# A change to a kernel

A Trainium2 kernel in raw Bass. Each change is traced through the code before it is run; then its result is given, and at the end why.

## The inputs

From the reference program:

~~~python
D_MODEL = 1024
BATCH = 1
SEQ = 256
DEPTH = 2
N_MIXERS = 2
N_REC_LAYERS = (DEPTH + 1) // 2
N_ATT_LAYERS = DEPTH // 2
EPS = 1e-6
D_RNN = D_MODEL
RG_BLOCKS = 4
RG_BW = D_RNN // RG_BLOCKS
CONV_W = 4
RG_C = 8.0
H_ATT = 16
D_QK = 64
D_V = 64
D_LAT = 128
H_IDX = 8
D_IDX = 64
TOPK_MAX = 256
Q_BLOCK = 128
ATT_SCALE = D_QK ** -0.5
IDX_W_SCALE = (H_IDX ** -0.5) * (D_IDX ** -0.5)
ATT_IN_SPLITS = [H_ATT * D_QK,
                 H_ATT * D_QK + D_LAT,
                 H_ATT * D_QK + D_LAT + H_IDX * D_IDX,
                 H_ATT * D_QK + D_LAT + H_IDX * D_IDX + D_IDX]
ATT_IN_DIM = ATT_IN_SPLITS[-1] + H_IDX
NUM_BUCKETS = 32
MAX_DISTANCE = 128
MAX_EXACT = NUM_BUCKETS // 2
D_FF = 4 * D_MODEL
DEPTH_2 = 1
GRID_W = 64
CTX_LEN = 256
D_BRANCH = D_MODEL // 2
NA_HEAD_DIM = 64
NA_HEADS = D_BRANCH // NA_HEAD_DIM
WIN_ROWS = 8
WIN_COLS = 16
Q_COLS = 16
BAND_COLS = min(Q_COLS + WIN_COLS, GRID_W)
SHORT_CONV_W = 3
CONF_CONV_W = 31
N_BRANCH = 3
NEG_INF = -1e30
def setup_inputs(seed=0):
    out = dict(first_inputs(seed))
    for name, value in second_inputs(seed + 1).items():
        if name != "x":
            out[name + "_2"] = value
    return out
def setup_inputs(seed=0):
    import zlib
    import numpy as np
    out = dict(_drawn_inputs(seed))
    spreads = {}
    factors = {'rec_b_a': 8.0,
     'rec_b_x': 8.0,
     'att_kv_norm_g': 7.488,
     'ctx_2': 2.742,
     'q_norm_g_2': 8.0,
     'k_norm_g_2': 8.0,
     'rpb_2': 52.912,
     'conv_conf_b_2': 8.0,
     'ln_conf_g_2': 5.851,
     'ln_conf_b_2': 25.811}
    for name, (base, spread) in spreads.items():
        noise = np.random.default_rng([zlib.crc32(name.encode()), seed]).standard_normal(out[name].shape)
        drawn = base * np.exp(spread * noise) if base else spread * noise
        out[name] = __import__('jax').numpy.asarray(drawn.astype(out[name].dtype))
    for name, factor in factors.items():
        out[name] = (out[name] * factor).astype(out[name].dtype)
    return out
~~~

## The kernel

This version passes the check below. Parts that the changes do not touch are left out, as marked.

~~~python
from contextlib import ExitStack
import numpy as np
import concourse.bass as bass
from concourse import mybir
ADA_AT = [[], [], [0, 1, 2, 3], [4, 5, 6, 7], [8, 9, 10, 11]]
def plan():
    p = []
    p += [("B", "w_ada_2", 0, 256 * j) for j in ADA_AT[0]]
    p += [("B", "rec_w_in", 0, 1024 + 256 * j) for j in range(4)]
    p += [("R", "rec", 0, half) for half in range(2)]
    p += [("B", "rec_w_in", 0, 256 * j) for j in range(4)]
    p += [("D", "rec_w_out", 0, j) for j in range(4)]
    p += [("B", "w_ada_2", 0, 256 * j) for j in ADA_AT[2]]
    for layer in range(2):
# ... lines 15 to 19 left out
        if layer == 0:
            p += [("B", "w_ada_2", 0, 256 * j) for j in ADA_AT[3]]
            p += [("C", "att_w_in", 0, j) for j in (0, 1)]
# ... lines 23 to 26 left out
    p += [("Q", "w_in_2", 4 * i, 512 * c) for c in (1, 2, 0) for i in (0, 1)]
# ... lines 28 to 32 left out
    for br, name in ((1, "w_out_b_2"), (0, "w_out_a_2"), (2, "w_out_c_2")):
        if br == 2:
            p += [("B", "w_in_2", 0, 5120 + 256 * i) for i in (0, 1)]
        for n in (0, 1):
            p.append(("Q", name, 0, 512 * n))
            p += [("B", "w_in_2", 0, 5632 + 1024 * br + 512 * n + 256 * i) for i in (0, 1)]
    p += [("D", "w_o_2", 0, j) for j in range(4)]
    return p
WIDTH = {"B": 2048, "D": 2048, "Q": 2048, "C": 1056, "R": 2048}
COLS = {}
def columns():
# ... lines 44 to 50 stand in the diff
    ):
        out[name] = at
        at += n
    out["end"] = at
    return out
# ... lines 56 to 58 left out
        if isinstance(a, (list, tuple)):
            out += flat(a)
        elif a is not None:
            out.append(a)
    return out
# ... lines 64 to 69 stand in the diff
        self.eng, self.fn, self.after, self.cost, self.dma = eng, fn, flat(after), cost, dma
        self.ways = {eng: (fn, cost)}
        self.first, self.second = eng, None
        if other is not None:
            self.second = other[0]
            self.ways[other[0]] = other[1:]
        self.name, self.prio, self.table = name, prio, table
        self.signals = False
        self.value = 0
class Ring:
    def __init__(self, items):
        self.items, self.n, self.free = list(items), 0, {}
    def take(self):
        i = self.items[self.n % len(self.items)]
        self.n += 1
        return i, self.free.get(i, [])
    def give(self, i, *handles):
        self.free[i] = flat(handles)
# ... lines 88 to 92 left out
class Queues:
# ... lines 94 to 96 left out
    def add(self, eng, fn, after=(), cost=100, dma=None, name="", prio=0, table=None,
            other=None):
        op = Op(eng, fn, after, cost, dma, name, prio + self.bias, table, other)
        self.ops.append(op)
        return op
    def order(self, rounds=8):
        ops = self.ops
        for i, o in enumerate(ops):
# ... lines 105 to 109 left out
        for _ in range(rounds):
# ... lines 111 to 123 left out
    def tails(self, chain):
        state, order = {}, []
        for root in self.ops:
            if root in state:
                continue
            stack = [(root, 0)]
# ... lines 130 to 145 left out
    def pass_(self, chain):
# ... lines 147 to 151 left out
        free = {e: 0.0 for e in queues}
# ... lines 153 to 158 left out
        for _ in range(len(ops)):
# ... lines 160 to 169 left out
            if o.second is not None:
                f2 = max(free[o.second], o.at) + o.ways[o.second][1]
                if f2 + SWAP < t + o.ways[e][1]:
                    o.eng = e = o.second
                    t = max(free[e], o.at)
# ... lines 175 to 180 left out
            if e == "sp":
                free[e] = t + 60
                bus = max(t, bus) + cost
                o.end = bus + 2000
            else:
                free[e] = o.end = t + cost
# ... lines 187 to 193 left out
    def number(self, queues, sems):
# ... lines 195 to 199 left out
        for e, q in queues.items():
            for o in q:
                if o.dma is not None:
                    o.sem = o.dma
                    count[o.dma] = count.get(o.dma, 0) + 16
                    o.value = count[o.dma]
# ... lines 206 to 210 left out
    def write(self, e, engine, queue, sems):
        seen = {}
        for o in queue:
# ... lines 214 to 219 left out
                if seen.get(s, 0) < v:
                    engine.wait_ge(sems[s], v)
                    seen[s] = v
            last = o.fn(engine)
            if o.dma is not None:
# ... lines 225 to 231 stand in the diff
    PLAN = plan()
    Q = Queues()
    NRAW, NW = 3, 4
    base = [(nc.sbuf_base + 63) // 64 * 64]
    def sb(name, shape, dt=F32, at=None):
# ... lines 237 to 243 left out
    RAW = sb("RAW", [128, NRAW, 2048])
    WH = sb("WH", [128, NW, 2048], F32R)
# ... lines 246 to 250 left out
    XBh = sb("XBh", [128, 8, 256], F32R)
    XBl = sb("XBl", [128, 8, 256], F32R)
    CP = sb("CP", [128, C["end"]])
# ... lines 254 to 272 left out
    (SC, AR, ADA, CS, AB), arena = area(arena, [
        ("SC", [128, 8, 128], F32R), ("AR", [128, 256], F32), ("ADA", [128, 24, 2], F32),
        ("CS", [128, 2, 16], F32), ("AB", [128, 2, 8], F32)])
# ... lines 276 to 280 left out
    def cc(name, i=0, n=1):
        return CP[:, C[name] + i:C[name] + i + n]
    def dve(fn, after, n, kind="tt", **k):
        per = {"tt": 1.04, "cp": 0.52, "ts": 0.52, "stt": 1.04}[kind]
        fixed = {"tt": 70, "cp": 70, "ts": 130, "stt": 130}[kind]
        return Q.add("dve", fn, after, fixed + per * n, **k)
    def act(fn, after, n, ptr=False, **k):
        return Q.add("act", fn, after, 60 + 0.85 * n + (93 if ptr else 0), **k)
    def pool(fn, after, n, **k):
        return Q.add("pool", fn, after, 150 + 2.1 * n, **k)
    def pe(fn, after, cost, **k):
        return Q.add("pe", fn, after, cost, **k)
    def dma(dst, src, after, sem, nbytes, **k):
        return Q.add("sp", lambda e: e.dma_start(dst, src), after, nbytes / 360.0, dma=sem, **k)
    dma_sems = []
    def dsem(name):
        dma_sems.append(name)
        return name
    stack = ExitStack()
    PS = [stack.enter_context(nc.psum_tensor(f"ps{i}", [128, 512], F32)) for i in range(8)]
    free = {i: [] for i in range(8)}
    nh = dve(lambda e: e.memset(NH[:, :], -0.5), [], 8)
    ld_x = [dma(X[:, t, :], x[t * 128:(t + 1) * 128, :], [], dsem(f"x{t}"), 1 << 19, prio=1e8 - t * 2e7) for t in range(2)]
    ld_id = dma(CP[:, 0:128], cp[:, 0:128], [], dsem("id"), 1 << 16, prio=0.9e8)
    ld_rest = dma(CP[:, 128:C["end"]], cp[:, 128:C["end"]], [], dsem("cp"), 512 * (C["end"] - 128))
    ld_cp = [ld_id, ld_rest]
    gring = Ring([0, 1])
    gsems = [dsem("g0"), dsem("g1")]
    def load_g(i):
        s, fr = gring.take()
        return s, dma(GB[:, s, :], gb[i], fr, gsems[s], 1 << 19, prio=0 if i else 0.5e8)
    rsems = [dsem(f"raw{i}") for i in range(NRAW)]
# ... lines 313 to 315 left out
    def chunk(kind, name=None, parts=True):
# ... lines 317 to 324 left out
        ld = dma(RAW[:, r, 0:width], src, wring["read"].get(i - NRAW, []), rsems[r], 512 * width, name=f"ld{i}")
# ... lines 326 to 335 left out
        for a in range(2):
            h = width // 2
            sl = slice(a * h, (a + 1) * h)
            hi = act(lambda e, sl=sl: e.copy(WH[:, s, sl], RAW[:, r, sl]), [ld, rel], h, name=f"hi{i}",
# ... lines 340 to 356 left out
        last = None
# ... lines 358 to 376 left out
        last = after
# ... lines 378 to 416 left out
    def copyhl(dst, srcap, src_f, after, n, war=(), psum=False):
        dh, dl = dst
        hi = act(lambda e: e.copy(dh, srcap), [after, war], n,
# ... lines 420 to 425 left out
    def square_sum(src, n, scale, after, out=None):
# ... lines 427 to 439 left out
    def transposes(src, after):
        b, fr = tring.take()
        o = pe(lambda e: [e.transpose(PS[b][:, q * 128:(q + 1) * 128], src[:, q * 128:(q + 1) * 128], cc("id", 0, 128))
                          for q in range(4)][-1], [after, fr, ld_id], 436, name="tr")
        return b, o
    def norm_to(xt, g, g_ld, xready, war, kdeps):
        xh, xl = xt
        used = []
        for t in range(2):
            acc, sq = [], []
            for n in range(2):
                a, o = square_sum(X[:, t, n * 512:(n + 1) * 512], 512, 1.0 / 32, [xready[t][n]])
# ... lines 452 to 455 left out
            for n in range(2):
                sl = slice(n * 512, (n + 1) * 512)
                o = dve(lambda e, sl=sl, t=t, r=r: e.scalar_tensor_tensor(
                    out=XN[:, t, sl], in0=X[:, t, sl], scalar=r, in1=GB[:, g, sl], op0=ALU.mult, op1=ALU.mult),
                    [p, g_ld, xready[t][n], xnfree[t]], 512, "stt")
# ... lines 461 to 471 left out
    def residual(last):
        out = [[None, None], [None, None]]
        for t in range(2):
            for n in range(2):
                b = 2 * t + n
                o = dve(lambda e, t=t, n=n, b=b: e.tensor_tensor(
                    X[:, t, n * 512:(n + 1) * 512], PS[b][:, :], X[:, t, n * 512:(n + 1) * 512], ALU.add),
                    [last[b]], 512)
                free[b] = [o]
                out[t][n] = o
        return out
    XA, XB = (XAh, XAl), (XBh, XBl)
    def kd():
        return {k: [] for k in range(8)}
    def finish(handles):
        so = dsem("out")
        for t in range(2):
            dma(out[t * 128:(t + 1) * 128, :], X[:, t, :], handles, so, 1 << 19, name="out")
    bring = {"r": Ring([0, 1, 2, 3, 4, 5, 6, 7])}
    def put(b, *handles):
        free[b] = flat(handles)
        if b > 5:
            tring.give(b, handles)
    def take():
# ... lines 496 to 501 stand in the diff
    a1 = act(lambda e: e.activation(TH, CV, AF.Tanh, scale=0.5), [ld_cp], 16, table="exp")
    a2 = dve(lambda e: e.scalar_tensor_tensor(out=SV, in0=TH, scalar=1.0, in1=CV, op0=ALU.add, op1=ALU.mult), [a1], 16)
    a2 = dve(lambda e: e.tensor_scalar(SV, SV, 0.5, None, ALU.mult), [a2], 16)
# ... lines 505 to 517 stand in the diff
        o = None
        for half in range(2):
            def fn(e, half=half):
                for k in range(4 * half, 4 * half + 4):
                    h, l = passes(c, k * 256, 256)
                    e.matmul(PS[b][:, 0:256], SC[:, k, :], h, start=k == 0, stop=False)
                    last = e.matmul(PS[b][:, 0:256], SC[:, k, :], l, start=False, stop=k == 7)
# ... lines 525 to 542 stand in the diff
    (XR, XC, RT, IT, STn, AT), _ = area(arena, [
        ("XR", [128, 8, 260], F32), ("XC", [128, 8, 256], F32),
        ("RT", [128, 4, 512], F32), ("IT", [128, 4, 512], F32), ("STn", [128, 4, 512], F32),
        ("AT", [128, 4, 512], F32)])
    LM = stat(16 * 5)
# ... lines 548 to 553 left out
    o1 = small(lambda e: e.tensor_scalar(NL, cc("lam", 0, 8), -1.0, None, ALU.mult), ld_cp)
    o2 = small(lambda e: e.tensor_tensor(AL, NL, cc("lam", 0, 8), ALU.max), o1)
    o3 = act(lambda e: e.activation(EX, AL, AF.Exp, scale=-1.0), [o2], 8, table="exp")
    o4 = small(lambda e: e.tensor_scalar(DN, EX, 2.0, None, ALU.add), o3)
# ... lines 558 to 560 left out
    o8 = small(lambda e: e.tensor_scalar(PO, Z2, 1.0 / 17, 1.0 / 15, ALU.mult, ALU.add), o7)
    for d in (13, 11, 9, 7, 5, 3, 1):
        o8 = small(lambda e: e.tensor_tensor(PO, PO, Z2, ALU.mult), o8)
        o8 = small(lambda e, d=d: e.tensor_scalar(PO, PO, 1.0 / d, None, ALU.add), o8)
# ... lines 565 to 567 left out
    o11 = small(lambda e: e.tensor_tensor(SP, SP, PO, ALU.add), o9, o10)
# ... lines 569 to 575 left out
    def xr_chunk(j):
        c = chunk("B", "rec_w_in")
        b, fr = take()
        last = bchunk(c, XA, b, kda, fr)
        release(c, last)
        use_a.append(last)
        ev = act(lambda e: e.copy(XR[:, 2 * j:2 * j + 2, 3:259], PS[b][:, :].rearrange("p (c s) -> p c s", c=2)),
                 [last], 512, name="xr")
        put(b, ev)
        for ch in (2 * j, 2 * j + 1):
            o = act(lambda e, ch=ch: e.activation(XC[:, ch, :], XR[:, ch, 0:256], AF.Identity, scale=cc("cw", ch), bias=cc("cb", ch)),
                    [ev, zero, ld_cp], 256, True)
            for k in range(1, 4):
                o = dve(lambda e, ch=ch, k=k: e.scalar_tensor_tensor(
                    out=XC[:, ch, :], in0=XR[:, ch, k:k + 256], scalar=cc("cw", 8 * k + ch), in1=XC[:, ch, :],
                    op0=ALU.mult, op1=ALU.add), [o, ev], 256, "stt")
# ... lines 592 to 597 left out
    for half in range(2):
        c = chunk("R", parts=False)
        rel = []
        for bi in range(2):
            blk = 2 * half + bi
            ri_use[blk] = []
            for which in range(2):
# ... lines 605 to 617 left out
                sig[blk, which] = [act(lambda e, b=b, m=m, dst=dst, bn=bn, blk=blk: e.activation(
                    dst[:, blk, m * 256:(m + 1) * 256], PS[b][:, m * 256:(m + 1) * 256], AF.Sigmoid,
                    bias=cc(bn, 2 * blk + m)), [last, c8_ready, ld_cp], 256, True, table="sig", name="sig") for m in range(2)]
                put(b, sig[blk, which])
# ... lines 622 to 635 left out
    for blk in range(4):
        q = act(lambda e, blk=blk: e.activation(RT[:, blk, :], AT[:, blk, :], AF.Square), [ex[blk], sig[blk, 2]], 512)
        v = dve(lambda e, blk=blk: e.scalar_tensor_tensor(
            out=STn[:, blk, :], in0=RT[:, blk, :], scalar=1.0, in1=STn[:, blk, :], op0=ALU.add, op1=ALU.mult), [q], 512, "stt")
# ... lines 640 to 642 left out
        scans[blk] = [dve(lambda e, blk=blk, m=m: e.tensor_tensor_scan(
            XR[:, 2 * blk + m, 0:256], AT[:, blk, m * 256:(m + 1) * 256], IT[:, blk, m * 256:(m + 1) * 256], 0.0,
            ALU.mult, ALU.add), [u, ex[blk]], 256) for m in range(2)]
    rec_end = []
    for j in range(4):
        c = chunk("B", "rec_w_in")
        b, fr = take()
        last = bchunk(c, XA, b, kda, fr)
# ... lines 651 to 655 left out
        put(b, o)
        y = dve(lambda e, sl=sl: e.tensor_tensor(XC[:, sl, :], XR[:, sl, 0:256], XC[:, sl, :], ALU.mult), [scans[j], o], 512)
        hl = copyhl((XBh[:, sl, :], XBl[:, sl, :]), XC[:, sl, :], XC[:, sl, :], [y], 512)
        kdy[2 * j] = kdy[2 * j + 1] = hl
        rec_end.append(hl)
    bring["r"] = Ring([0, 1, 2, 3, 4, 5])
    g1 = load_g(1)
    last = {}
    dchunks([chunk("D", "rec_w_out"), chunk("D", "rec_w_out")], [0, 2], XB, kdy, True, False, last, False)
# ... lines 665 to 673 stand in the diff
        (HTh, HTl, RL, SQ), end = area(arena, [
            (f"HTh{layer}", [128, 3, 512], F32R), (f"HTl{layer}", [128, 3, 512], F32R),
            (f"RL{layer}", [128, 2, 512], F32), (f"SQ{layer}", [128, 2, 512], F32)])
        ring = Ring([0, 1, 2])
        ring.free = {i: arena_war for i in range(3)}
        tr = Ring([0, 1])
        tr.free = {i: arena_war for i in range(2)}
        ub = Ring([4, 5])
        use = []
        last = {}
        held = []
        def up(j):
            c = chunk("B", "mlp_w_up")
            b, _ = ub.take()
            o = bchunk(c, XA, b, kda, free[b])
# ... lines 689 to 693 left out
            free[b] = [r]
# ... lines 695 to 700 left out
        def down(js, hs, first, lastone):
            cs = [chunk("D", "mlp_w_down") for _ in js]
# ... lines 703 to 706 left out
            else:
                use2 = {c.i: [] for c in cs}
                for t in range(2):
                    for n in range(2):
                        b = 2 * t + n
                        for q, c in enumerate(cs):
# ... lines 713 to 722 left out
            if during is not None:
                during(j, end, arena_war)
        down([14, 15], held[14:16], False, True)
        return last, use
    for j in ADA_AT[2]:
# ... lines 728 to 736 stand in the diff
    g2 = load_g(2)
    kda = kd()
    norm_to(XA, g2[0], g2[1], xready, use_a2, kda)
    (QT, QI, KI, CT, CN, UK, UV, KC, SCO, RLh, MS, BI, BM, LG, PT, QL, OL), _ = area(arena, [
        ("QT", [128, 8, 256], F32), ("QI", [128, 4, 256], F32), ("KI", [128, 256], F32), ("CT", [128, 256], F32),
# ... lines 742 to 746 left out
    ld_uk = dma(UK[:, :], uk, ar, dsem("uk"), 1 << 19)
    ld_uv = dma(UV[:, :], uv, ar, dsem("uv"), 1 << 19)
    cs = [chunk("C"), chunk("C")]
    rel = []
    kc = []
    for t in range(2):
        b, fr = take()
        items = [(cs[k // 4], (k % 4) // 2, (k % 4) * 264, k) for k in range(8)]
        o = aform(items, XA, t, b, 264, kda, [fr], True, True)
        rel.append(o)
        ev = act(lambda e, b=b, t=t: e.copy(KC[:, t, :], PS[b][:, 0:264]), [o, ar], 264)
        put(b, ev)
# ... lines 759 to 763 left out
    for t in range(2):
        acc, sq = square_sum(KC[:, t, 128:256], 128, 1.0, [kc[t]])
        r, p = rstd([acc], 1.0 / 128, [sq])
        o = dve(lambda e, t=t, r=r: e.scalar_tensor_tensor(
            out=CN[:, t, :], in0=KC[:, t, 128:256], scalar=r, in1=cc("gkv", 0, 128), op0=ALU.mult, op1=ALU.mult),
# ... lines 769 to 771 left out
        def two(e, b=b, t=t):
            e.transpose(PS[b][:, 0:128], KC[:, t, 0:128], cc("id", 0, 128))
            return e.transpose(PS[b][:, 128:256], CN[:, t, :], cc("id", 0, 128))
        tr = pe(two, [kc[t], o, fr], 220, name="tr")
        e1 = act(lambda e, b=b, t=t: e.copy(KI[:, t * 128:(t + 1) * 128], PS[b][:, 0:128]), [tr, ar], 128)
        e2 = act(lambda e, b=b, t=t: e.copy(CT[:, t * 128:(t + 1) * 128], PS[b][:, 128:256]), [tr, ar], 128)
# ... lines 778 to 780 left out
        wi.append((wt, dve(lambda e, wt=wt, t=t: e.tensor_scalar(wt, KC[:, t, 256:264], (8 ** -0.5) * (64 ** -0.5), None, ALU.mult),
                           [kc[t]], 8)))
    def proj(dst, j):
        c = chunk("B", "att_w_in")
        b, fr = take()
        o = bchunk(c, XA, b, kda, fr)
        release(c, o)
        use_d.append(o)
        ev = act(lambda e: e.copy(dst[:, 2 * j:2 * j + 2, :], PS[b][:, :].rearrange("p (m q) -> p m q", m=2)), [o, ar], 512)
# ... lines 790 to 822 left out
        o = dve(lambda e, a1=a1: e.tensor_tensor(SCO[:, a1 - 128:a1], SCO[:, a1 - 128:a1], cc("cmask", 0, 128), ALU.add),
                [sprev[t], ld_cp], 128)
# ... lines 825 to 832 left out
    bisems = [dsem(f"bi{i}") for i in range(4)]
# ... lines 834 to 839 left out
    def head(h):
        m, hp = h // 2, 64 * (h % 2)
        i, fr = biring.take()
        ld = dma(BI[:, i, :], dbias[h], [fr, ar], bisems[i], 1 << 17)
# ... lines 844 to 867 left out
        for t, (a0, a1) in enumerate(spans):
            nm = stat()
            v = dve(lambda e, a0=a0, a1=a1, nm=nm: e.tensor_tensor_reduce(
                LG[:, g, a0:a1], PS[b2][:, a0:a1], BM[:, j, a0:a1], -1.0, 3e38, ALU.add, ALU.min, nm),
# ... lines 872 to 876 left out
        put(b2, adds)
        bmring.give(j, adds)
        rr = dve(lambda e: e.reciprocal(rc, sums), exs, 2)
        for t, (a0, a1) in enumerate(spans):
            norm.append(dve(lambda e, a0=a0, a1=a1, t=t: e.tensor_scalar(
                LG[:, g, a0:a1], LG[:, g, a0:a1], rc[:, t:t + 1], None, ALU.mult), [rr], a1 - a0, "ts"))
        tb, fr = tring.take()
        def trp(e):
            for n in range(3):
                last = e.transpose(PS[tb][:, n * 128:(n + 1) * 128], LG[:, g, n * 128:(n + 1) * 128], cc("id", 0, 128))
# ... lines 887 to 890 left out
        ev = act(lambda e: e.copy(PT[:, pt, :], PS[tb][:, 0:384]), [tr, fr, ar], 384)
# ... lines 892 to 896 left out
        o = pe(pv, [ev, cn, free[b3]], 650)
        ptring.give(pt, o)
        ol, fr = olring.take()
        oe = act(lambda e: e.copy(OL[:, ol, :], PS[b3][:, 0:256]), [o, fr, ar], 256)
        put(b3, oe)
        if h % 4 == 0:
            bo = otring.take()[0]
            ot["b"], ot["free"], ot["os"] = bo, free[bo], []
        bo = ot["b"]
        col = 256 * ((h % 4) // 2)
        o = pe(lambda e: e.matmul(PS[bo][hp:hp + 64, col:col + 256], UV[:, h * 64:(h + 1) * 64], OL[:, ol, :], start=True, stop=True),
               [oe, ld_uv, ot["free"]], 432)
        olring.give(ol, o)
        ot["os"].append(o)
        if h % 4 == 3:
            k = h // 4 * 2
            src = PS[bo][:, :].rearrange("p (k q) -> p k q", k=2)
            hl = copyhl((XBh[:, k:k + 2, :], XBl[:, k:k + 2, :]), src, src, ot["os"], 512, war_xb, True)
            put(bo, hl)
# ... lines 916 to 918 left out
        heads.append(head(h))
    att_end = heads[-4:]
    g3 = load_g(3)
    last = {}
    dchunks([chunk("D", "att_w_o"), chunk("D", "att_w_o")], [0, 2], XB, kdo, True, False, last, False)
# ... lines 924 to 932 stand in the diff
        out=AB[:, wch, :], in0=ADA[:, 8:16, wch], scalar=1.0, in1=cc("g2", 0, 8), op0=ALU.add, op1=ALU.mult),
        [ada_done[j] for j in range(8)], 8) for wch in range(2)]
    shift_ready = [ada_done[j] for j in range(4)]
    kdc = kd()
    def modulated(xt, t, n, tr, b, wch, war, tile, tile_free, kdeps):
        xh, xl = xt
        es = []
        for q4 in range(4):
            k = 4 * n + q4
            es.append(act(lambda e, q4=q4, k=k: e.activation(
                tile[:, q4 * 128:(q4 + 1) * 128], PS[b][:, q4 * 128:(q4 + 1) * 128], AF.Identity,
                bias=ADA[:, k, wch:wch + 1], scale=AB[:, wch, k:k + 1]), [tr, ab, shift_ready, tile_free], 128, True))
# ... lines 945 to 947 left out
        hi = dve(lambda e: e.tensor_copy(dh, src), [es, war], 512, "cp")
        lo = dve(lambda e: e.tensor_tensor(dl, src, dh.bitcast(F32), ALU.subtract), [hi, war], 512)
        for k in range(4 * n, 4 * n + 4):
            kdeps[k].append([hi, lo])
        return [hi, lo]
    tile_ring = Ring([0, 1])
    ctx_end = []
    def during(j, end, war):
# ... lines 956 to 958 left out
        Q.bias = CB
        (CX, TB), _ = area(end, [("CX%d" % t, [128, 1024], F32), ("TB%d" % t, [128, 2, 512], F32)])
        ld = dma(CX[:, :], ctx[t * 128:(t + 1) * 128, :], [war, ctx_end], dsem(f"ctx{t}"), 1 << 19)
# ... lines 962 to 967 left out
        for n in range(2):
# ... lines 969 to 971 left out
            i, fr = tile_ring.take()
            o = modulated(XB, t, n, tr, b, 1, use_b, TB[:, i, :], [fr, war], kdc)
            tile_ring.give(i, o)
            ctx_end.append([o, tr])
        Q.bias = 0
# ... lines 977 to 985 stand in the diff
        ("TT", [128, 3, 512], F32), ("NB", [128, 2, 512], F32)])
    (QQ, KT, VV, LG2, P2), _ = area(at, [
        ("QQ", [128, 4, 256], F32), ("KT", [128, 4, 512], F32), ("VV", [128, 4, 512], F32),
        ("LG2", [128, 2, 512], F32), ("P2", [128, 4, 256], F32)])
    (GT, MAC, MTh, MTl), _ = area(at, [
# ... lines 991 to 993 left out
    ttring.free = {i: flat(ar) for i in range(3)}
    kda = kd()
    x1 = [None, None]
    for t in range(2):
        acc, sq = [], []
        for n in range(2):
            a, o = square_sum(X[:, t, n * 512:(n + 1) * 512], 512, 1.0 / 32, [xready[t][n]])
# ... lines 1001 to 1004 left out
        for n in range(2):
            sl = slice(n * 512, (n + 1) * 512)
            o = dve(lambda e, sl=sl, t=t, r=r: e.scalar_tensor_tensor(
                out=X[:, t, sl], in0=X[:, t, sl], scalar=r, in1=GB[:, g4[0], sl], op0=ALU.mult, op1=ALU.mult),
                [p, g4[1], xready[t]], 512, "stt")
# ... lines 1010 to 1013 left out
        x1[t] = used
        r, p = rstd(acc, None, sq)
        trs = []
        for n in range(2):
            sl = slice(n * 512, (n + 1) * 512)
            v = dve(lambda e, sl=sl, t=t, r=r: e.tensor_scalar(XN[:, t, sl], X[:, t, sl], r, None, ALU.mult),
                    [p, used, xnfree[t]], 512, "ts")
            b, tr = transposes(XN[:, t, sl], [v])
            trs.append(tr)
            i, fr = ttring.take()
            o = modulated(XA, t, n, tr, b, 0, use_a3, TT[:, i, :], fr, kda)
# ... lines 1025 to 1043 stand in the diff
    kt_done, vv_done, qq_done = [], {}, []
    def tokens(cs, xt, kdeps, t):
        b, fr = take()
        items = [(cs[k // 4], (k % 4) // 2, (k % 4) * 512, k) for k in range(8)]
        return b, aform(items, xt, t, b, 512, kdeps, [fr], True, True)
    def headnorm(b, o, dst, gcol, g_ready):
# ... lines 1050 to 1053 left out
        v = dve(lambda e: e.tensor_reduce(ss, tl.rearrange("p (h d) -> p h d", h=8), AX.X, ALU.add), [sq], 512)
        v2 = dve(lambda e: e.tensor_scalar(ss, ss, 1.0 / 64, 1e-6, ALU.mult, ALU.add), [v], 8)
# ... lines 1056 to 1058 left out
        put(b, v)
# ... lines 1060 to 1065 left out
    def value(b, o, s):
        e1 = act(lambda e: e.copy(VV[:, s, :], PS[b][:, :]), [o, ar], 512)
        put(b, e1)
        vv_done[s] = e1
    ck = [chunk("Q", "w_in_2"), chunk("Q", "w_in_2")]
    cv = [chunk("Q", "w_in_2"), chunk("Q", "w_in_2")]
    rk, rv = [], []
    for xt, kdeps, base_s in ((XB, kdc, 2), (XA, kda, 0)):
        for t in range(2):
# ... lines 1075 to 1077 left out
            kt_done.append(headnorm(b, o, KT[:, :, s * 128:(s + 1) * 128], cc("kg"), ld_cp))
# ... lines 1079 to 1088 left out
    cq = [chunk("Q", "w_in_2"), chunk("Q", "w_in_2")]
    rq = []
    for t in range(2):
        b, o = tokens(cq, XA, kda, t)
        rq.append(o)
        qq_done.append(headnorm(b, o, QQ[:, :, t * 128:(t + 1) * 128], qg, qg_ready))
# ... lines 1095 to 1102 left out
    YB, YC = [(XBh[:, 4 * z:4 * z + 4, :], XBl[:, 4 * z:4 * z + 4, :]) for z in range(2)]
# ... lines 1104 to 1150 left out
    nbsem = [dsem("nb0"), dsem("nb1")]
    zpad = [dve(lambda e, i=i: e.memset(NB[:, i, 256:512], 0.0), [ar], 256) for i in range(2)]
    nbring = Ring([0, 1])
    nbring.free = {0: flat(ar), 1: flat(ar)}
# ... lines 1155 to 1157 left out
    lring.free = {0: flat(ar), 1: flat(ar)}
    abring = Ring([4, 5])
    yaf = {"b": None}
    ya_done = {}
    def nahead(h):
        m, hp = h // 2, 64 * (h % 2)
        evs = []
        for t in range(2):
            nb, fr = nbring.take()
            ld = dma(NB[:, nb, 0:256], nbias[h, t], [fr], nbsem[nb], 1 << 17)
# ... lines 1168 to 1226 left out
    yb_done, yc_done = {}, {}
# ... lines 1228 to 1238 left out
        yb_done[j] = hl
        return hl
    def conformer():
        cz = []
        for j in range(2):
            b, o = zchunk()
            gate_use.append(o)
            cz.append(silu2(b, o, two(AZ, j), [ya_done[2 * j], ya_done[2 * j + 1]]))
        b, fr = take()
        def mean(e):
            for c4 in range(4):
                last = e.matmul(PS[b][:, 0:256], cc("ones", 0, 128), UU[:, c4, :], start=c4 == 0, stop=c4 == 3)
            return last
        o = pe(mean, [[conv_u[c4] for c4 in range(4)], fr, ld_cp], 1728)
# ... lines 1253 to 1258 left out
        def var(e):
            for t in range(2):
                for c4 in range(4):
                    at = (c4 % 2) * 256 + t * 128
                    last = e.matmul(PS[b][:, 256 + 2 * t:258 + 2 * t], CV2[:, c4 // 2, at:at + 128], cc("ones", 0, 2),
# ... lines 1264 to 1267 left out
        v = dve(lambda e: e.tensor_scalar(ve, PS[b][:, 256:260].rearrange("p (t o) -> p t o", o=2)[:, :, 0], 1e-6, None, ALU.add), [o2], 2)
        p = pool(lambda e: e.tensor_tensor(rs, ve, NH[:, 0:2], ALU.pow), [v, nh], 2, name="pow")
        dg = [dve(lambda e, t=t: e.tensor_scalar(CV2[:, 0, t * 128:(t + 1) * 128], cc("id", 0, 128), rs[:, t:t + 1], 512.0,
                                                 ALU.mult, ALU.mult), [p], 128, "ts") for t in range(2)]
        lnv = []
        o3 = pe(lambda e: e.matmul(PS[b][:, 256:512], cc("ones", 0, 128), CV2[:, 0, 0:256], start=True, stop=True), [dg], 432)
        for j in range(2):
# ... lines 1275 to 1278 left out
            put(b, lnv)
            ns = [dve(lambda e, ch=ch: e.tensor_scalar(UU[:, ch, :], UU[:, ch, :], cc("lg", ch), cc("lb", ch), ALU.mult, ALU.add),
# ... lines 1281 to 1283 left out
            v = dve(lambda e, j=j, i=i: e.scalar_tensor_tensor(out=two(UU, j), in0=TT[:, i, :], scalar=1.0, in1=two(UU, j),
                                                               op0=ALU.add, op1=ALU.mult), [a], 512, "stt")
            ttring.give(i, v)
            v = dve(lambda e, j=j: e.scalar_tensor_tensor(out=two(UU, j), in0=two(UU, j), scalar=0.25, in1=two(AZ, j),
                                                          op0=ALU.mult, op1=ALU.mult), [v, cz[j]], 512, "stt")
            yc_done[j] = copyhl((two(YC[0], j), two(YC[1], j)), two(UU, j), two(UU, j), [v], 512, ctx_used)
# ... lines 1290 to 1292 left out
    shortconv(1)
    nahead(2)
    shortgate(0)
    nahead(3)
    yb_last = shortgate(1)
# ... lines 1298 to 1320 stand in the diff
    mt_done = kd()
    def branch(br, name, ys, ydone, first, lastone):
        yh, yl = ys
        for n in range(2):
            c = chunk("Q", name)
            rel = []
            for i2 in range(2):
# ... lines 1328 to 1337 left out
                put(bg, th)
                q = 2 * n + i2
                if first:
                    v = dve(lambda e, i=i, b=b, q=q: e.scalar_tensor_tensor(
                        out=two(MAC, q), in0=TT[:, i, :], scalar=1.0, in1=PS[b][:, :], op0=ALU.add, op1=ALU.mult),
                        [th, last, mac_over], 512, "stt")
                    put(b, v)
                else:
                    v = dve(lambda e, i=i, b=b: e.scalar_tensor_tensor(
                        out=TT[:, i, :], in0=TT[:, i, :], scalar=1.0, in1=PS[b][:, :], op0=ALU.add, op1=ALU.mult),
                        [th, last], 512, "stt")
                    put(b, v)
                    v = dve(lambda e, i=i, q=q: e.tensor_tensor(two(MAC, q), two(MAC, q), TT[:, i, :], ALU.add), [v, mac[q]], 512)
# ... lines 1351 to 1359 left out
    branch(1, "w_out_b_2", YB, yb_done, True, False)
    branch(0, "w_out_a_2", (YAh, YAl), ya_done, False, False)
    conformer()
    branch(2, "w_out_c_2", YC, yc_done, False, True)
    gt = []
    for n in range(2):
        i, fr = ttring.take()
        dg = [dve(lambda e, q4=q4, i=i, n=n: e.tensor_scalar(
            TT[:, i, q4 * 128:(q4 + 1) * 128], cc("id", 0, 128), ADA[:, 16 + 4 * n + q4, 0:1], None, ALU.mult),
            [fr, ld_cp, [ada_done[j] for j in range(8, 12)]], 128, "ts") for q4 in range(4)]
        b, fr = take()
        o = pe(lambda e, i=i, b=b: e.matmul(PS[b][:, :], cc("ones", 0, 128), TT[:, i, :], start=True, stop=True), [dg, fr], 858)
# ... lines 1372 to 1375 left out
    last = {}
    dchunks([chunk("D", "w_o_2"), chunk("D", "w_o_2")], [0, 2], (MTh, MTl), mt_done, True, False, last, False)
    dchunks([chunk("D", "w_o_2"), chunk("D", "w_o_2")], [4, 6], (MTh, MTl), mt_done, False, True, last, True)
    so = dsem("out")
# ... lines 1380 to 1388 left out
    return run(nc, Q, stack, dma_sems)
def run(nc, Q, stack, dma_sems):
    queues = Q.order()
    sems = {n: stack.enter_context(nc.semaphore(f"s_{n}")) for n in ["pe", "act", "dve", "pool"] + dma_sems}
    Q.number(queues, sems)
    with nc.Block() as block:
        @block.sync
        def _(e):
            Q.write("sp", e, queues["sp"], sems)
            e.wait_ge(sems["out"], Q.count["out"])
        @block.tensor
        def _(e):
            Q.write("pe", e, queues["pe"], sems)
        @block.scalar
        def _(e):
            Q.write("act", e, queues["act"], sems)
        @block.vector
        def _(e):
            Q.write("dve", e, queues["dve"], sems)
        @block.gpsimd
        def _(e):
            Q.write("pool", e, queues["pool"], sems)
    stack.close()
    return Q
def host_weights(i):
    parts = []
    for kind, name, layer, a in plan():
# ... lines 1416 to 1419 left out
        elif kind == "Q":
# ... lines 1421 to 1425 left out
        elif kind == "C":
            v = i[name][0][a * 512:(a + 1) * 512]
            m = np.concatenate([v[:, 1664:1728], v[:, 1664:1728], v[:, 1024:1152], v[:, 1728:1736]], 1).reshape(4, 128, 264)
        else:
            m = np.stack([i[n][0][2 * a + b][kk * 128:(kk + 1) * 128] for b in range(2) for n in ("rec_w_a", "rec_w_x")
                          for kk in range(2)])
        parts.append(np.ascontiguousarray(m.transpose(1, 0, 2)).reshape(-1))
    return np.concatenate(parts)
def host_constants(i):
    C = columns()
    cp = np.zeros((128, C["end"]), np.float32)
    def put(name, v):
        cp[:v.shape[0], C[name]:C[name] + v.shape[1]] = v
    def cols(v):
        return v.reshape(-1, 128).T
    put("id", np.eye(128, dtype=np.float32))
    q, s = np.arange(128)[:, None], np.arange(128)[None]
# ... lines 1443 to 1449 stand in the diff
    for n, k in (("cb", "rec_conv_b"), ("ba", "rec_b_a"), ("bx", "rec_b_x"), ("lam", "rec_lambda"), ("fb", "conv_conf_b_2"),
                 ("lg", "ln_conf_g_2"), ("lb", "ln_conf_b_2"), ("c", "c_2")):
        put(n, cols(i[k][0]))
    put("cctx", cols(i["c_ctx_2"]))
    for n, k in (("qg", "q_norm_g_2"), ("kg", "k_norm_g_2")):
        put(n, np.concatenate([i[k][0], i[k][0]])[:, None])
    put("sw", np.concatenate([cols(v) for v in i["conv_short_w_2"][0]], 1))
    put("fw", np.concatenate([cols(v) for v in i["conv_conf_w_2"][0]], 1))
    return cp
def t5_buckets(n):
    import math
    n = np.maximum(n, 0)
    large = 16 + (np.log(np.maximum(n, 1).astype(np.float32) / np.float32(16)) / np.float32(math.log(8)) * np.float32(16)).astype(np.int32)
    return np.where(n < 16, n, np.minimum(large, 31))
def host_biases(i):
    q, s = np.arange(128)[:, None], np.arange(256)[None]
    d = 128 + q - s
    db = np.where((d >= 0)[None], i["rel_bias"][t5_buckets(d)].transpose(2, 0, 1), np.float32(-1e30)).astype(np.float32)
    qq, kk = np.arange(256)[:, None], np.arange(256)[None]
    r, qc, kr, kc = qq // 64, qq % 64, kk // 64, kk % 64
    c0 = np.clip(qc - 8, 0, 48)
    ok = (kc >= c0) & (kc < c0 + 16)
    dr, dc = kr - r + 7, np.clip(kc - qc, -15, 15) + 15
    nb = np.where(ok[None], i["rpb_2"][0][:, dr, dc], np.float32(-1e30)).astype(np.float32)
    return np.ascontiguousarray(db), np.ascontiguousarray(nb.reshape(8, 2, 128, 256))
def arrays_of(i):
    i = {k: np.asarray(v) for k, v in i.items()}
    db, nb = host_biases(i)
    g = np.concatenate([i["norm_mix_g"][0:1], i["norm_mlp_g"][0:1], i["norm_mix_g"][1:2], i["norm_mlp_g"][1:2],
                        i["final_norm_g"][None]])
    return {
        "w": host_weights(i), "x": i["x"][0], "ctx": i["ctx_2"][0], "cp": host_constants(i),
        "gb": np.ascontiguousarray(np.repeat(g[:, None], 128, 1)), "dbias": db, "nbias": nb,
        "uk": np.ascontiguousarray(i["att_w_uk"][0].reshape(8, 128, 128).transpose(1, 0, 2)).reshape(128, 1024),
        "uv": np.ascontiguousarray(i["att_w_uv"][0].transpose(1, 0, 2)).reshape(128, 1024),
    }
def kernel(**inputs):
# ... lines 1487 to 1491 left out
    for name, a in arrays_of(inputs).items():
        a = np.ascontiguousarray(a)
        arrays[f"in_{name}_dram"] = a
        args[name] = nc.dram_tensor(f"in_{name}_dram", a.shape, _mybir.dt.from_np(a.dtype), kind="ExternalInput").ap()
    o = nc.dram_tensor("out_0_dram", (256, 1024), _mybir.dt.float32, kind="ExternalOutput").ap()
    build(nc, out=o, **args)
    r = _run(nc, [arrays], core_ids=[0])
    return r.results[0]["out_0_dram"].reshape(1, 256, 1024)
~~~

## The check

Each version is built for the chip and then run in the instruction-level simulator with its race detector on. The run must end, and the outputs must be finite and agree with the reference within bounds. A version can fail by a data race, a semaphore race, a deadlock, NaN or inf, wrong values, a read of memory that it has not written, or a refusal by the build. The simulator fills memory that was never written with NaN and refuses most reads of bytes that still belong to an earlier tile.

## Change 1, to the kernel above

~~~diff
--- before.py
+++ after.py
@@ -44,7 +44,7 @@
     at = 0
     out = {}
     for name, n in (
-        ("id", 128), ("cmask", 128), ("ones", 128), ("gkv", 128), ("sel", 2),
+        ("id", 128), ("cmask", 128), ("ones", 128), ("gkv", 128), ("sel", 8),
         ("g2", 8), ("bada", 48), ("cw", 32), ("cb", 8), ("ba", 8), ("bx", 8), ("lam", 8),
         ("qg", 1), ("kg", 1), ("sw", 12), ("fw", 124), ("fb", 4), ("lg", 4), ("lb", 4),
         ("c", 8), ("cctx", 8),
@@ -64,6 +64,7 @@
 CHAINED = ("pe",)
 PW = 0
 CB = 20000
+WARM = 22
 SWAP = 1e9
 class Op:
     def __init__(self, eng, fn, after, cost, dma, name, prio, table, other):
@@ -225,7 +226,7 @@
                 last.then_inc(sems[o.dma], 16)
             elif o.signals:
                 last.then_inc(sems[e], 1)
-def build(nc: bass.Bass, w, x, ctx, cp, gb, dbias, nbias, uk, uv, out, stop=None, dbg=0):
+def build(nc: bass.Bass, w, x, ctx, cp, gb, dbias, nbias, uk, uv, out):
     F32, F32R = mybir.dt.float32, mybir.dt.float32r
     ALU, AF, AX = mybir.AluOpType, mybir.ActivationFunctionType, mybir.AxisListType
     C = columns()
@@ -496,6 +497,12 @@
         b, _ = bring["r"].take()
         return b, free[b] if b < 6 else tring.free.get(b, [])
     zsc = dve(lambda e: e.memset(SC[:, :, :].bitcast(F32), 0.0), [], 1024)
+    o = None
+    for _ in range(WARM):
+        o = pe(lambda e: e.matmul(PS[5][:, :], SC[:, 0, :], SC[:, 0:4, :].rearrange("p a b -> p (a b)"), start=True, stop=True),
+           [zsc, o], 430, name="warm", prio=-1e7)
+        free[5] = [o]
+    warmed = free[5]
     CV = CP[:, C["c"]:C["c"] + 16]
     TH = CS[:, 0, :]
     SV = CS[:, 1, :]
@@ -505,13 +512,14 @@
     sc_ready = []
     for wch in range(2):
         s = SV[:, 8 * wch:8 * wch + 8]
-        hi = act(lambda e, s=s, wch=wch: e.copy(SC[:, :, 2 * wch], s), [a2, zsc], 8)
+        hi = act(lambda e, s=s, wch=wch: e.copy(SC[:, :, 2 * wch], s), [a2, warmed], 8)
         lo = dve(lambda e, s=s, wch=wch: e.tensor_tensor(SC[:, :, 2 * wch + 1], s, SC[:, :, 2 * wch].bitcast(F32), ALU.subtract),
-                 [hi, zsc], 8)
+                 [hi, warmed], 8)
         sc_ready += [hi, lo]
     aring = Ring([4, 5])
     ada_done = {}
-    arl = [[]]
+    arl = [[], [], []]
+    zar = dve(lambda e: e.memset(AR[:, :], 0.0), [], 256)
     def ada(j):
         c = chunk("B", "w_ada_2")
         b, _ = aring.take()
@@ -525,18 +533,24 @@
                 return last
             o = pe(fn, [c.ready[half], free[b], sc_ready, o], 8 * 109, name="ada")
         release(c, o)
-        r = act(lambda e: e.copy(AR[0:4, :], PS[b][0:4, 0:256]), [o, arl[0]], 256)
+        g, q = j // 4, j % 4
+        arl[g].append(act(lambda e: e.copy(AR[32 * q:32 * q + 4, :], PS[b][0:4, 0:256]), [o, zar, arl[g - 1] if g else None], 256))
+        free[b] = [arl[g][-1]]
+        if q < 3:
+            return
         def cols(e):
             for m in range(2):
-                last = e.matmul(PS[b][:, 256 + 2 * m:258 + 2 * m], AR[0:4, m * 128:(m + 1) * 128],
-                                CP[0:4, C["sel"]:C["sel"] + 2], start=True, stop=True)
+                last = e.matmul(PS[b][:, 256 + 8 * m:264 + 8 * m], AR[:, m * 128:(m + 1) * 128], cc("sel", 0, 8), start=True, stop=True)
             return last
-        p = pe(cols, [r], 430)
-        arl[0] = [p]
+        p = pe(cols, [arl[g], ld_cp], 430, name="cols")
+        arl[g] = [p]
         v = dve(lambda e: e.tensor_tensor(
-            ADA[:, 2 * j:2 * j + 2, :].rearrange("p a b -> p (a b)"), PS[b][:, 256:260], cc("bada", 4 * j, 4), ALU.add), [p], 4)
+            ADA[:, 8 * g:8 * g + 8, :].rearrange("p (q m) w -> p m q w", m=2),
+            PS[b][:, 256:272].rearrange("p (m q w) -> p m q w", m=2, w=2),
+            cc("bada", 16 * g, 16).rearrange("p (q m w) -> p m q w", m=2, w=2), ALU.add), [p], 16)
         free[b] = [v]
-        ada_done[j] = v
+        for k in range(4):
+            ada_done[4 * g + k] = v
     g0 = load_g(0)
     kda = kd()
     norm_to(XA, g0[0], g0[1], [[o, o] for o in ld_x], [], kda)
@@ -665,9 +679,6 @@
     dchunks([chunk("D", "rec_w_out"), chunk("D", "rec_w_out")], [4, 6], XB, kdy, False, True, last, True)
     use_b = [last[b] for b in range(4)]
     xready = residual(last)
-    if stop == "rec":
-        finish(xready)
-        return run(nc, Q, stack, dma_sems)
     def mlp(layer, xready, g, xt_war, arena_war, during=None):
         kda = kd()
         norm_to(XA, g[0], g[1], xready, xt_war, kda)
@@ -728,9 +739,6 @@
         ada(j)
     last, use_a2 = mlp(0, xready, g1, use_a, [rec_end], None)
     xready = residual(last)
-    if stop == "mlp0":
-        finish(xready)
-        return run(nc, Q, stack, dma_sems)
     mlp_end = [last[b] for b in range(4)]
     for j in ADA_AT[3]:
         ada(j)
@@ -924,9 +932,6 @@
     dchunks([chunk("D", "att_w_o"), chunk("D", "att_w_o")], [4, 6], XB, kdo, False, True, last, True)
     use_b = [last[b] for b in range(4)]
     xready = residual(last)
-    if stop == "dsa":
-        finish(xready)
-        return run(nc, Q, stack, dma_sems)
     for j in ADA_AT[4]:
         ada(j)
     ab = [dve(lambda e, wch=wch: e.scalar_tensor_tensor(
@@ -977,9 +982,6 @@
     last, use_a3 = mlp(1, xready, g3, use_d, [att_end], during)
     g4 = load_g(4)
     xready = residual(last)
-    if stop == "mlp1":
-        finish([xready, ctx_end])
-        return run(nc, Q, stack, dma_sems)
     mlp_end = [[last[b] for b in range(4)], ctx_end]
     (YAh, YAl, AZ, TT, NB), at = area(arena, [
         ("YAh", [128, 4, 256], F32R), ("YAl", [128, 4, 256], F32R), ("AZ", [128, 4, 256], F32),
@@ -1025,19 +1027,6 @@
             ttring.give(i, o)
         xnfree[t] = trs
     x1 = [x1, xnfree[0], xnfree[1]]
-    if stop == "hc":
-        so = dsem("out")
-        dma(out[0:128, :].rearrange("p (c s) -> p c s", c=4), XBh[:, 0:4, :].bitcast(F32), [kdc[k] for k in range(8)], so, 1 << 18)
-        dma(out[128:256, :].rearrange("p (c s) -> p c s", c=4), XBh[:, 4:8, :].bitcast(F32), [kdc[k] for k in range(8)], so, 1 << 18)
-        return run(nc, Q, stack, dma_sems)
-    if stop == "hA":
-        so = dsem("out")
-        dma(out[0:128, 0:48], ADA[:, :, :].rearrange("p a b -> p (a b)"), [kdc[k] for k in range(8)]+[kda[0]], so, 1 << 18)
-        dma(out[0:128, 48:64], AB[:, :, :].rearrange("p a b -> p (a b)"), [kdc[k] for k in range(8)], so, 1 << 18)
-        return run(nc, Q, stack, dma_sems)
-    if stop == "x1":
-        finish([x1, kda[0], kda[7]])
-        return run(nc, Q, stack, dma_sems)
     bring["r"] = Ring([0, 1, 2, 3])
     qg = stat()
     qg_ready = dve(lambda e: e.tensor_scalar(qg, cc("qg"), 0.125, None, ALU.mult), [ld_cp], 1)
@@ -1298,23 +1287,6 @@
     (CV2,), _ = area(tmp, [("CV2", [128, 2, 512], F32)])
     for h in (4, 5, 6, 7):
         nahead(h)
-    if stop == "br":
-        so = dsem("out")
-        h = [ya_done[m] for m in range(4)] + [yb_done[j] for j in range(2)] + [yc_done[j] for j in range(2)]
-        for n, ap in enumerate((YAh[:, :, :], YAl[:, :, :], YB[0], YB[1], YC[0], YC[1])):
-            rr = 128 * (n % 2)
-            if n // 2 == dbg:
-                dma(out[rr:rr + 128, :].rearrange("p (c s) -> p c s", c=4), ap.bitcast(F32), h, so, 1 << 18)
-        if dbg == 3:
-            for n in range(2):
-                dma(out[128 * n:128 * n + 128, :].rearrange("p (c s) -> p c s", c=2), KT[:, 2 * n:2 * n + 2, :], h, so, 1 << 18)
-        if dbg == 4:
-            for n in range(2):
-                dma(out[128 * n:128 * n + 128, :].rearrange("p (c s) -> p c s", c=2), VV[:, 2 * n:2 * n + 2, :], h, so, 1 << 18)
-        if dbg == 5:
-            dma(out[0:128, :].rearrange("p (c s) -> p c s", c=4), QQ[:, :, :], h, so, 1 << 18)
-            dma(out[128:256, :].rearrange("p (c s) -> p c s", c=4), AZ[:, :, :], h, so, 1 << 18)
-        return run(nc, Q, stack, dma_sems)
     mac_over, mt_over, gt_over = logit_ops, pv_ops, logit_ops
     gate_use = []
     mac = {}
@@ -1443,7 +1415,11 @@
     put("cmask", np.where(s <= q, 0, -1e30).astype(np.float32))
     put("ones", np.full((128, 128), 1 / 512, np.float32))
     put("gkv", np.repeat(i["att_kv_norm_g"], 128, 0))
-    put("sel", np.array([[1, 0], [1, 0], [0, 1], [0, 1]], np.float32))
+    sel = np.zeros((128, 8), np.float32)
+    for r in range(4):
+        for k in range(4):
+            sel[32 * r + k, 2 * r + k // 2] = 1
+    put("sel", sel)
     put("g2", cols(i["norm_g_2"][0]))
     put("bada", np.repeat(cols(i["b_ada_2"][0]), 2, 1))
     put("cw", np.concatenate([cols(v) for v in i["rec_conv_w"][0]], 1))
~~~

### Trace

1. The hunks in order.
   - `columns()`: "sel" goes from 2 to 8 columns, so every later CP offset moves by 6 fp32.
   - `WARM = 22`; `stop` and `dbg` leave the signature of `build`.
   - 22 PE matmuls read SC and write PS[5]; `free[5]` and `warmed` name the last.
   - The SC copies `hi` and `lo` wait on `warmed` instead of `zsc`.
   - `arl` becomes three lists; `zar` clears AR.
   - `ada(j)`: the evacuation goes to AR rows 32q..32q+3. One `cols` and one add per four j write PS[b][:, 256:272] and ADA[:, 8g:8g+8].
   - The `if stop == ...` blocks go.
   - The host `sel` becomes [128, 8].

2. CP layout. id 0..127, cmask 128..255, ones 256..383, gkv 384..511, sel 512..519, g2 from 520. Could a later constant be read at an old offset? Both device and host index through `columns()`: `CP[:, C[name] + i:C[name] + i + n]` and `cp[:v.shape[0], C[name]:...]`. `ld_rest` copies `128:C["end"]`, and the dram shape comes from the host array, so all move together. Growth is 24 bytes per partition; the arena total cannot be formed from the printed lines.

3. Warm matmuls, operands. Stationary is SC[:, 0, :], [128, 128]; moving is SC[:, 0:4, :] flattened to 512 contiguous F32R elements; output is PS[5], 512 fp32, one whole bank. The Trainium skill on PSUM caps a matmul output at one 2 KiB bank, and 512 fp32 is exactly that. Who wrote SC? `zsc` clears all [128, 8, 128] through an F32 view, and each warm op lists `[zsc, o]`. On the first trip o is None, which `flat` drops. The values are zeros, exact in either dtype, and the bank receives zeros. No uninitialised read results.

4. Warm matmuls, ordering among themselves. Trips 1, 11 and 22 all write PS[5] with `start=True, stop=True`. The tensor engine page of the Trainium skill says MATMULs start and complete in program order, so writes to the bank land in turn, and the last completing implies all 22 completed. Nobody reads the zeros.

5. Can another user of bank 5 overlap a warm matmul? Users take it through `free[5]`; among them, `take()` returns `free[b] if b < 6`, `ada` uses `free[b]`, and `up` uses `free[b]`. Calls of these are made after the warm loop, so the first bank-5 user carries the last warm op as a dependency, also if the low `prio=-1e7` places the warm ops late. Banks above 5 belong to `tring`. The loop leaves `free[5] = [o]`, which closes it.

6. SC rewritten while the PE still reads it? `hi` writes SC[:, :, 0] and SC[:, :, 2], inside the range that the warm matmuls read. It waits `[a2, warmed]`; `lo` waits `[hi, warmed]`. The WAW against `zsc` is now indirect: the first warm waits for `zsc`, the last warm follows it on PE, `hi` waits for that. The chain of waits is complete. Is there a cycle? Warm depends on `zsc` alone, `hi` on warm, `ada` on `sc_ready`. Nothing leads back to `zsc`, which has no dependency.

7. `zar` has `after=[]`. Does AR hold an earlier owner's bytes? AR is allocated together with SC from the starting arena, and `area` returns an advanced `arena` that the later `area(arena, ...)` calls start from; SC is likewise first written by `zsc`. So AR is first touched by `zar`.

8. `ada` by hand, group 0. `aring` gives banks 4, 5, 4, 5.
   - j=0: g=0, q=0, b=4; ACT copies PS[4][0:4, 0:256] to AR[0:4]; free[4] = [that copy]; return.
   - j=1: q=1, b=5, rows 32..35.
   - j=2: q=2, b=4, whose matmuls wait for j=0's copy through `free[b]`; rows 64..67.
   - j=3: q=3, b=5, whose matmuls wait for j=1's copy; rows 96..99; then `cols`.
   
   Output starts are 0, 32, 64, 96, with 4 partitions, all within AR, and input starts at 0. The SBUF page of the Trainium skill gives each operand its own start address with one shared channel count, so input and output may start on different partitions. ACT may read PSUM and write SBUF.

9. Does `cols` read AR before it is whole? It waits `[arl[g], ld_cp]`: arl[0] holds four copies at that moment, and `Op` flattens the list into its own. Each copy waited for `zar`, so rows such as 4..31 are zero for the reader. sel is covered by `ld_cp`.

10. Group 1, j=4: the copy waits `arl[0]`, by now `[p]`, the read of AR by group 0. That covers the overwrite. j=7 closes with arl[1]; j=8..11 wait for arl[1]=[p] in the same way and end at g=2, the third list. `ADA_AT` gives 0..3, 4..7, 8..11, so j rises in order and `q < 3` never skips a group.

11. Bank 5 at q=3. The accumulation used columns 0..255, and `cols` writes 256..263 and 264..271. Each has `start=True`; the Trainium skill on PSUM says that this clears bits over the bank, not data. Does the second destroy the first's result, or the first an open sum? The first result's bytes stay, and the 0..255 sum was already evacuated since p waits for the copy. `v` waits for p, and `free[b] = [v]` replaces the temporary entry before anyone else is built on bank 5.

12. Arithmetic of `cols`. K=128, M=128, N=8: output[c, col] = sum over p of AR[p, 128m+c] * sel[p, col]. Host sel has ones at [32r+k, 2r+k//2]. Rows k=0,1 are hi and lo of wch 0; k=2,3 those of wch 1, since `hi` writes column 2*wch and `lo` 2*wch+1. So column 2r+w is the hi+lo sum for j=4g+r. Correct.

13. The add. ADA index 8g + 2q + m equals 2j+m, as before. PSUM index 256+8m+2q+w matches the matmul start 256+8m plus column 2q+w. bada is `np.repeat(..., 2, 1)`, so its index is 2k+w = 16g+4q+2m+w, which `(q m w)` from 16g gives. For g=2 it ends at 48, the width of bada. All views are p, 2, 4, 2: three free dims, steps 2, 4, 1 on output and bada. Too many dims? The VectorE operand page of the Trainium skill calls the tensor-tensor layout three 3-D patterns, and the SBUF page keeps the partition count apart from the step pairs, so three free dims fit. Only one input is in PSUM.

14. Readers of ADA. `ab` takes `ada_done[0..7]`, `shift_ready` 0..3, the gate 8..11; all are used after the `ADA_AT[4]` loop, when every entry exists. q, b and g are locals of one call, so the closures do not rebind.

15. Removed blocks. They ran only for a set `stop`, and `kernel` calls `build(nc, out=o, **args)` without it. No wait of the normal path goes with them. Whether a left-out line names `stop` is not visible.

16. Weighing. No fault was found. The riskiest new access is the rewriting of AR for the next group, closed by `arl[g - 1] if g else None`; next is `hi` writing SC behind the warm reads, closed by `[a2, warmed]`. Remaining doubt lies in the three-dim add and the shifted ACT output at build. The forecast is that the version passes.

Verdict before the run: it passes the check (chance of passing: 90 in 100).

### Result

The version passed the check.

## Why change 1 passed

A near version failed with a data race:

~~~text
RaceCondition: Single-core race (core 0)
WRITE(SC_63) without proper synchronization with prior op READ(SC_63) which is PE instruction #38, but this WRITE is only synchronized with PE instructions through #35.
Prior Instruction I-688 :  PE Matmult out=[dt.float32@ps5_set:[[512, 128], [1, 512]]] in=[dt.float32r@SC_63_set:[[1024, 128], [1, 512]], dt.float32r@SC_63_set:[[1024, 128], [1, 128]]] start_tensor_calc=True stop_tensor_calc=True tile_size=(128, 128) tile_position=(0, 0) 
Current Instruction I-7033 : ACT TensorCopy wait:S[s_dve]>=25 out=[dt.float32r@SC_63_set:[[1024, 128], [128, 8]]] in=[dt.float32@CS_66_set+16:[[32, 128], [1, 8]]]  update:S[s_act]++1
~~~

From that version to this one:

~~~diff
--- before.py
+++ after.py
@@ -498,7 +498,8 @@
         return b, free[b] if b < 6 else tring.free.get(b, [])
     zsc = dve(lambda e: e.memset(SC[:, :, :].bitcast(F32), 0.0), [], 1024)
+    o = None
     for _ in range(WARM):
         o = pe(lambda e: e.matmul(PS[5][:, :], SC[:, 0, :], SC[:, 0:4, :].rearrange("p a b -> p (a b)"), start=True, stop=True),
-           [zsc], 430, name="warm", prio=-1e7)
+           [zsc, o], 430, name="warm", prio=-1e7)
         free[5] = [o]
     warmed = free[5]
~~~

The place that breaks most easily is the rewriting of SC while the warm matmuls still read it. `hi` writes `SC[:, :, 2 * wch]` and `lo` writes the next column; both overlap `SC[:, 0:4, :]` and `SC[:, 0, :]`, which each of the 22 matmuls reads. Both now wait on `warmed`, and `warmed = free[5]` holds only the handle of the op made last.

The line that keeps this right is `[zsc, o], 430, name="warm", prio=-1e7)`. Each warm op depends on the one before, so the op made last is also the last of the 22 on PE, and waiting for it covers them all.

In the near version the list was `[zsc]`. The warm ops were then mutually unordered for the scheduler in `Q.order()`, and the op made last need not stand last in the queue. The message shows this: an ACT TensorCopy into SC_63 is synchronized with PE only through #35, while PE instruction #38, a matmul into ps5 reading SC_63, comes later. The copy's printed wait is on `s_dve`; which wait ordered it after PE #35 is not shown. Since the copy lists `warmed`, the op made last stood at or before #35; why the scheduler put it there is not shown, as its sorting lines are left out.

On a chip. No chip run of this version is shown, and a pass in the simulator leaves that open.

The trace in hindsight. The forecast was right. Step 6, resting on the chain `[zsc, o]` quoted in step 3, decides it. Its phrase "inside the range that the warm matmuls read" is too wide: of the eight elements per partition that one `hi` writes, the matmuls read only those with k from 0 to 3, which is enough for the hazard. Step 4 is incomplete: it credits program order alone for "the last completing implies all 22 completed"; program order follows the queue as scheduled, and only the `o` dependency makes the op made last the last queued. Step 5 needs the same chain for bank 5. Steps 8 to 13 recount correctly: rows 0, 32, 64, 96, columns 256 to 271, bada up to 48. The pass settles, for this check, the doubts of step 16 about the three-dim add and the shifted ACT output. Steps 2 and 7 rest partly on left-out lines, the arena size and the body of `area`.

To carry over. When a scheduler may reorder a loop of ops and a later writer waits on the last handle only, check that each op depends on the one before it, so that this handle covers every earlier reader.
